# A change to a kernel

A Trainium2 kernel in Tile for eight cores. Each change is traced through the code before it is run; then its result is given, and at the end why.

## The inputs

From the reference program:

~~~python
D_MODEL = 1024
BATCH = 1
SEQ = 2048
DEPTH = 1
GRID_W = 64
CTX_LEN = 256
POOL_GROUPS = 4
POOL_GROUP_DIM = 128
POOL_WIDTH = POOL_GROUPS * POOL_GROUP_DIM
POOL_WINDOWS = (2, 4, 8, 16)
DIFF_HEADS = 4
DIFF_HEAD_DIM = 64
DIFF_WIDTH = DIFF_HEADS * 2 * DIFF_HEAD_DIM
GQA_HEADS = 8
GQA_KV_HEADS = 2
GQA_HEAD_DIM = 64
GQA_GROUP = GQA_HEADS // GQA_KV_HEADS
GQA_WIDTH = GQA_HEADS * GQA_HEAD_DIM
GQA_KV_WIDTH = GQA_KV_HEADS * GQA_HEAD_DIM
N_BRANCHES = 3
BRANCH_WIDTH = 512
IN_SPLITS = (POOL_WIDTH, POOL_WIDTH, DIFF_WIDTH, DIFF_WIDTH, DIFF_WIDTH, DIFF_WIDTH,
             GQA_WIDTH, GQA_KV_WIDTH, GQA_KV_WIDTH, GQA_WIDTH, N_BRANCHES * D_MODEL)
IN_WIDTH = 2 * POOL_WIDTH + 4 * DIFF_WIDTH + 2 * GQA_WIDTH + 2 * GQA_KV_WIDTH + N_BRANCHES * D_MODEL
ROPE_AXIS_DIM = 32
ROPE_BASE = 10000.0
Q_BLOCK = 128
NORM_EPS = 1e-6
kernel_name = "hybrid_pool_diffattn_gqa_diffusion_block"
_first_inputs = setup_float32
_narrow_inputs = setup_float32
~~~

The reference program's inputs, by name, type and shape, before any split over the cores:

~~~text
x: bfloat16 [1, 2048, 1024]
c: bfloat16 [1, 1024]
ctx: bfloat16 [1, 256, 1024]
c_ctx: bfloat16 [1024]
ada_w: bfloat16 [1, 1024, 3072]
ada_b: bfloat16 [1, 3072]
norm_g: bfloat16 [1, 1024]
w_in: bfloat16 [1, 1024, 7424]
pool_w: bfloat16 [1, 4, 128, 128]
pool_scale: bfloat16 [1, 512]
diff_q_norm: bfloat16 [1, 64]
diff_k_norm: bfloat16 [1, 64]
diff_lambda: bfloat16 [1, 4, 64]
diff_subln: bfloat16 [1, 128]
gqa_q_norm: bfloat16 [1, 64]
gqa_k_norm: bfloat16 [1, 64]
w_branch: bfloat16 [1, 3, 512, 1024]
w_out: bfloat16 [1, 1024, 1024]
~~~

## The kernel

This version passes the check below.

~~~python
import numpy as np
import concourse.bass as bass
from concourse import mybir
from concourse.kernels.custom_comms.operand import get_peer_info
from concourse.libnrt import PhysicalAddress
from concourse.replica_groups import logical_to_physical_core_id
F32 = mybir.dt.float32
BF = mybir.dt.bfloat16
FH = mybir.dt.float16
I32 = mybir.dt.int32
AF = mybir.ActivationFunctionType
OP = mybir.AluOpType
X = mybir.AxisListType.X
GROUPS = [list(range(8))]
EPS = 1e-6
ALL = ("core_a", "core_b", "hbm")
WINDOWS = (2, 4, 8, 16)
VW = 2 * 66 + 4 * 130
V1 = 132
def input_shard_spec():
    return {
        "ctx": (None, ALL, None),
        "ada_w": (None, None, ALL),
        "ada_b": (None, ALL),
    }
def _tables():
    t = np.arange(2048)
    inv = np.power(10000.0, -np.arange(0, 32, 2, dtype=np.float32) / 32.0).astype(np.float32)
    ar = (t // 64).astype(np.float32)[:, None] * inv[None]
    ac = (t % 64).astype(np.float32)[:, None] * inv[None]
    cos = np.concatenate([np.cos(ar), np.cos(ar), np.cos(ac), np.cos(ac)], 1)
    sin = np.concatenate([-np.sin(ar), np.sin(ar), -np.sin(ac), np.sin(ac)], 1)
    rope = np.stack([cos, sin], 1)
    rope = rope.reshape(8, 2, 128, 2, 64).transpose(0, 2, 1, 3, 4)
    cnt = np.zeros((4, 2048), np.float32)
    for g, w in enumerate(WINDOWS):
        left = w // 2
        right = w - 1 - left
        cnt[g] = np.minimum(t + right + 1, 2048) - np.maximum(t - left, 0)
    inv_cnt = (1.0 / cnt).reshape(4, 8, 256).transpose(1, 0, 2)
    mask = np.ones((8, 16), np.float32)
    mask[0, :8] = 0
    mask[7, 8:] = 0
    return (np.ascontiguousarray(rope.reshape(8, 128, 256), np.float32),
            np.ascontiguousarray(inv_cnt.reshape(8, 1, 1024), np.float32),
            np.ascontiguousarray(mask.reshape(8, 1, 16), np.float32))
def _route(arm, src, dst):
    base = arm.logical - arm.logical % 8
    a, b = (PhysicalAddress.from_phys(logical_to_physical_core_id(base + r, 0), node_id=0) for r in (src, dst))
    return get_peer_info(a, b)
def kernel(tc, ins, outs):
    nc = tc.nc
    V, A, G, PE, SY = nc.vector, nc.scalar, nc.gpsimd, nc.tensor, nc.sync
    out = outs[0]
    x, ctx, ada_w, ada_b = ins["x"], ins["ctx"], ins["ada_w"], ins["ada_b"]
    w_in = ins["w_in"][0].rearrange("(k p) n -> p k n", p=128)
    w_branch, w_out = ins["w_branch"], ins["w_out"]
    rope_np, cnt_np, mask_np = _tables()
    rope_d = nc.inline_tensor(rope_np, name="rope_tab")
    cnt_d = nc.inline_tensor(cnt_np, name="cnt_tab")
    mask_d = nc.inline_tensor(mask_np, name="mask_tab")
    id_d = nc.inline_tensor(np.eye(128, dtype=np.float16), name="ident_tab")
    recv = [[nc.dram_tensor(f"recv_rows{q}{h}", [7, 128, 512], BF) for h in range(2)] for q in range(2)]
    from contextlib import ExitStack
    with ExitStack() as es:
        const = es.enter_context(tc.tile_pool(name="const", bufs=1))
        sm = es.enter_context(tc.tile_pool(name="sm", bufs=4))
        wp = es.enter_context(tc.tile_pool(name="wp", bufs=6))
        pB = es.enter_context(tc.tile_pool(name="pB", bufs=3, space=bass.MemoryType.PSUM))
        pA = es.enter_context(tc.tile_pool(name="pA", bufs=1, space=bass.MemoryType.PSUM))
        es.enter_context(tc.manual_schedule(engines={mybir.EngineType.PE}))
        ee = es.enter_context(ExitStack())
        early = ee.enter_context(tc.tile_pool(name="early", bufs=1))
        wk = ee.enter_context(tc.tile_pool(name="wk", bufs=2))
        def two(name="two"):
            return pB.tile([128, 2, 512], F32, name=name, tag="s")
        def bank(name="bank", shape=(128, 512), dt=F32):
            return pB.tile(list(shape), dt, name=name, tag="s")
        cc = const.tile([128, 2, 8], BF, name="cc")
        SY.dma_start(out=cc[:, 0, :], in_=ins["c"][0].rearrange("(p k) -> p k", p=128))
        SY.dma_start(out=cc[:, 1, :], in_=ins["c_ctx"][:].rearrange("(p k) -> p k", p=128))
        aw = wp.tile([128, 8, 384], BF, name="aw", tag="wc")
        SY.dma_start(out=aw[:], in_=ada_w[0].rearrange("(p k) n -> p k n", p=128))
        ab = const.tile([1, 384], BF, name="ab")
        SY.dma_start(out=ab[:], in_=ada_b[:, :])
        xs = early.tile([48, 1024], BF, name="xs")
        SY.dma_start(out=xs[16:48, :], in_=ctx[0])
        pid = nc.sync.partition_id()
        x0 = [const.tile([128, 1024], BF, name=f"x0_{t}") for t in range(2)]
        for t in range(2):
            SY.dma_start(out=x0[t][:], in_=x[0, bass.ds(pid * 256 + t * 128, 128), :])
        SY.dma_start(out=xs[0:8, :], in_=x[0, bass.ds((pid * 256 + 2040) % 2048, 8), :])
        SY.dma_start(out=xs[8:16, :], in_=x[0, bass.ds((pid * 256 + 256) % 2048, 8), :])
        ident = const.tile([128, 128], FH, name="ident")
        SY.dma_start(out=ident[:], in_=id_d[:, :])
        RW = 1664 + 512
        rows = early.tile([1, RW], BF, name="rows")
        G.dma_start(out=rows[:, 0:1024], in_=ins["norm_g"][:, :])
        for i, nm in enumerate(("diff_k_norm", "gqa_k_norm", "diff_q_norm", "gqa_q_norm")):
            G.dma_start(out=rows[:, 1664 + 64 * i:1728 + 64 * i], in_=ins[nm][0:1, :])
        G.dma_start(out=rows[:, 1024:1536], in_=ins["pool_scale"][:, :])
        G.dma_start(out=rows[:, 1536:1664], in_=ins["diff_subln"][:, :])
        G.dma_start(out=rows[:, 1920:2176], in_=ins["diff_lambda"][0:1].rearrange("o a d -> o (a d)"))
        def wchunk(c0, n, after=None):
            if n == 512:
                w = wp.tile([128, 8, 512], BF, name="wc", tag="wc")
            else:
                w = early.tile([128, 8, n], BF, name="wn")
            if after is not None:
                V.tensor_copy(w[:, 0, 0:1], after)
            SY.dma_start(out=w[:, :, 0:n], in_=w_in[:, :, c0:c0 + n])
            return w
        ones = const.tile([128, 128], FH, name="ones")
        V.memset(ones[:], 1.0)
        onesb = const.tile([128, 128], BF, name="onesb")
        G.memset(onesb[:], 1.0)
        identb = const.tile([128, 128], BF, name="identb")
        G.tensor_copy(identb[:], ident[:])
        hls = [const.tile([128, 128], BF, name=f"hl{i}") for i in range(3)]
        for h_ in hls:
            G.memset(h_[:], 0.0)
        v_mine = const.tile([128, 2, VW], BF, name="v_mine")
        vc_mine = const.tile([32, VW], BF, name="vc_mine")
        G.memset(v_mine[:], 1.0)
        G.memset(vc_mine[:], 1.0)
        def rsqrt(ms, shape, tag):
            y = sm.tile(shape, F32, name="rs_y", tag=tag + "y")
            a = sm.tile(shape, F32, name="rs_a", tag=tag + "a")
            V.tensor_single_scalar(a[:].bitcast(I32), ms.bitcast(I32), 1, op=OP.logical_shift_right)
            V.tensor_scalar(out=y[:].bitcast(I32), in0=a[:].bitcast(I32), scalar1=-1.0, scalar2=float(0x5F3759DF), op0=OP.mult, op1=OP.add)
            for _ in range(2):
                V.tensor_mul(out=a[:], in0=y[:], in1=y[:])
                V.scalar_tensor_tensor(out=a[:], in0=a[:], scalar=-0.5, in1=ms, op0=OP.mult, op1=OP.mult)
                V.scalar_tensor_tensor(out=y[:], in0=a[:], scalar=1.5, in1=y[:], op0=OP.add, op1=OP.mult)
            return y
        th = sm.tile([128, 2, 8], F32, name="c_th")
        A.activation(th[:], cc[:], AF.Tanh, scale=0.5)
        V.tensor_scalar(out=th[:], in0=th[:], scalar1=1.0, scalar2=0.5, op0=OP.add, op1=OP.mult)
        cact = const.tile([128, 8, 2], FH, name="cact")
        V.tensor_mul(out=cact[:].rearrange("p k v -> p v k"), in0=th[:], in1=cc[:])
        adap = bank("adap")
        for j in range(3):
            for k in range(8):
                PE.matmul(adap[:, 2 * j:2 * j + 2], lhsT=aw[:, k, j * 128:(j + 1) * 128], rhs=cact[:, k, :], start=(k == 0), stop=False)
            PE.matmul(adap[:, 2 * j:2 * j + 2], lhsT=ab[0:1, j * 128:(j + 1) * 128], rhs=ones[0:1, 0:2], start=False, stop=True)
        ada_mine = const.tile([128, 6], F32, name="ada_mine")
        V.tensor_copy(ada_mine[:], adap[:, 0:6])
        ada = const.tile([128, 8, 6], F32, name="ada")
        w_dk = wchunk(1536, 512, after=ada_mine[:, 0:1])
        w_gkv = wchunk(3584, 256)
        rope = early.tile([128, 2, 2, 64], F32, name="rope")
        SY.dma_start(out=rope[:], in_=rope_d[bass.ds(pid, 1), :, :].rearrange("o p (t s d) -> (o p) t s d", t=2, s=2))
        w_dv = wchunk(2048, 512)
        w_dq = wchunk(1024, 512)
        w_gq = wchunk(3072, 512)
        hmask = const.tile([128, 16], F32, name="hmask")
        SY.dma_start(out=hmask[:], in_=mask_d[bass.ds(pid, 1), 0, :].to_broadcast([128, 16]))
        with tc.collective(replica_groups=GROUPS, shared_outs=[ada[:]], sems=1) as cc1:
            inc = cc1.remote_dma_broadcast_einops(ada[:], ada_mine[:], remote_sem=cc1.sems[0], repeat="R p f -> S p R f")
            cc1.wait_inc(cc1.sems[0], inc, acquire=[ada[:]])
        mod = ada[:].rearrange("p r (j v) -> p (r j) v", v=2)
        ss = const.tile([128, 3], F32, name="ss")
        G.memset(ss[:], 1.0)
        xr = ((x0[0], 128), (x0[1], 128), (xs, 48))
        for i, (t_, P) in enumerate(xr):
            sq = wk.tile([128, 1024], BF, name="sq", tag="sq")
            if i == 1:
                V.scalar_tensor_tensor(out=sq[:P], in0=t_[:], scalar=1.0, in1=t_[:], op0=OP.mult, op1=OP.mult, accum_out=ss[:P, i:i + 1])
            else:
                A.activation(sq[:P], t_[:], AF.Square, accum_out=ss[:P, i:i + 1])
        ms = sm.tile([128, 3], F32, name="ms")
        V.tensor_scalar(out=ms[:], in0=ss[:], scalar1=1.0 / 1024, scalar2=EPS, op0=OP.mult, op1=OP.add)
        rs = rsqrt(ms[:], [128, 3], "x")
        xn = []
        for i, (t_, P) in enumerate(xr):
            n_ = early.tile([P, 1024], FH, name=f"xn{i}")
            V.tensor_scalar_mul(out=n_[:], in0=t_[:], scalar1=rs[:P, i:i + 1])
            xn.append(n_)
        colp = bank("colp")
        for k in range(13):
            PE.matmul(colp[:, k:k + 1], lhsT=rows[0:1, k * 128:(k + 1) * 128], rhs=ones[0:1, 0:1], start=True, stop=True)
        cols = const.tile([128, 13], F32, name="cols")
        V.tensor_copy(cols[:], colp[:, 0:13])
        brp = bank("brp")
        PE.matmul(brp[:], lhsT=ones[0:1, :], rhs=rows[0:1, 1664:2176], start=True, stop=True)
        gf = early.tile([128, 4, 64], F32, name="gf")
        dl = const.tile([128, 4, 64], F32, name="dl")
        A.copy(gf[:, 0:2, :], brp[:, 0:128].rearrange("p (a d) -> p a d", d=64))
        A.activation(gf[:, 2:4, :], brp[:, 128:256].rearrange("p (a d) -> p a d", d=64), AF.Copy, scale=0.125)
        A.copy(dl[:], brp[:, 256:512].rearrange("p (a d) -> p a d", d=64))
        ra = early.tile([128, 4, 2, 64], FH, name="ra")
        rb = early.tile([128, 4, 2, 64], FH, name="rb")
        gs = early.tile([128, 4, 64], F32, name="gs")
        gv4 = gf[:].rearrange("p n (b s i) -> p (n b) s i", s=2, i=16)
        gs4 = gs[:].rearrange("p n (b s i) -> p (n b) s i", s=2, i=16)
        for s in range(2):
            G.tensor_copy(gs4[:, :, s, :], gv4[:, :, 1 - s, :])
        for n in range(4):
            G.tensor_tensor(out=ra[:, n], in0=rope[:, :, 0, :], in1=gf[:, None, n, :].to_broadcast([128, 2, 64]), op=OP.mult)
            G.tensor_tensor(out=rb[:, n], in0=rope[:, :, 1, :], in1=gs[:, None, n, :].to_broadcast([128, 2, 64]), op=OP.mult)
        sc1 = const.tile([128, 2, 8], F32, name="sc1")
        for v in range(2):
            V.scalar_tensor_tensor(out=sc1[:, v, :], in0=mod[:, 8:16, v], scalar=1.0, in1=cols[:, 0:8], op0=OP.add, op1=OP.mult)
        hT = const.tile([128, 8, 304], FH, name="hT")
        for k2 in range(4):
            hp = pB.tile([128, 2, 512], FH, name="hp", tag="s")
            for j in range(2):
                ks = slice((2 * k2 + j) * 128, (2 * k2 + j + 1) * 128)
                PE.transpose(hp[:, j, 0:128], xn[0][:, ks], ident[:])
                PE.transpose(hp[:, j, 128:256], xn[1][:, ks], ident[:])
                PE.transpose(hp[:, j, 256:304], xn[2][:, ks], ident[0:48, 0:48])
            for j in range(2):
                k = 2 * k2 + j
                if j:
                    A.activation(hT[:, k, 0:272], hp[:, j, 0:272], AF.Identity, scale=sc1[:, 0, k:k + 1], bias=mod[:, k, 0:1])
                else:
                    V.tensor_scalar(out=hT[:, k, 0:272], in0=hp[:, j, 0:272], scalar1=sc1[:, 0, k:k + 1], scalar2=mod[:, k, 0:1], op0=OP.mult, op1=OP.add)
                V.tensor_scalar(out=hT[:, k, 272:304], in0=hp[:, j, 272:304], scalar1=sc1[:, 1, k:k + 1], scalar2=mod[:, k, 1:2], op0=OP.mult, op1=OP.add)
        def proj(dst, P, lo, w, n, c0=0):
            for k in range(8):
                PE.matmul(dst, lhsT=hT[:, k, lo:lo + P], rhs=w[:, k, c0:c0 + n], start=(k == 0), stop=(k == 7))
        def rotate(src, P, heads, t, tag):
            nh = sum(n for n, _ in heads)
            raw = wk.tile([128, 640], FH, name="raw", tag="raw")
            sq = wk.tile([128, 640], F32, name="hsq", tag="hsq")
            w = nh * 64
            A.copy(raw[:P, 0:w], src)
            A.activation(sq[:P, 0:w], src, AF.Square)
            r = wk.tile([128, 640], FH, name="rot", tag=tag)
            t2 = wk.tile([128, 640], FH, name="ht2", tag="ht2")
            h0 = 0
            for n, kind in heads:
                a = raw[:P, h0 * 64:(h0 + n) * 64]
                d = r[:P, h0 * 64:(h0 + n) * 64]
                b = t2[:P, h0 * 64:(h0 + n) * 64]
                a3, d3 = (z.rearrange("p (h d) -> p h d", d=64) for z in (a, d))
                if t is None:
                    V.tensor_mul(out=d3, in0=a3, in1=gf[:P, None, kind, :].to_broadcast([P, n, 64]))
                else:
                    V.tensor_mul(out=d3, in0=a3, in1=ra[:P, None, kind, t, :].to_broadcast([P, n, 64]))
                    a5, b5 = (z.rearrange("p (h b s i) -> p h b s i", b=2, s=2, i=16) for z in (a, b))
                    r5 = rb[:P, kind, t, :].rearrange("p (b s i) -> p b s i", s=2, i=16)
                    for s in range(2):
                        G.tensor_tensor(out=b5[:, :, :, s, :], in0=a5[:, :, :, 1 - s, :], in1=r5[:, None, :, s, :].to_broadcast([P, n, 2, 16]), op=OP.mult)
                h0 += n
            return sq, r, t2
        def sums(sq, P, nh, dst):
            V.reduce_sum(dst, sq[:P, 0:nh * 64].rearrange("p (h d) -> p h d", d=64), axis=X)
        kT_mine = const.tile([128, 5, 288], FH, name="kT_mine")
        hk = const.tile([128, 3, 10], F32, name="hk")
        G.memset(hk[:], 1.0)
        krows = ((272, 32, None, 256), (0, 128, 0, 0), (128, 128, 1, 128))
        kr = []
        for i, (lo, P, t, col) in enumerate(krows):
            p = two("kp")
            proj(p[:P, 0, :], P, lo, w_dk, 512)
            proj(p[:P, 1, 0:128], P, lo, w_gkv, 128)
            sq, r, t2 = rotate(p[:P].rearrange("p a b -> p (a b)")[:, 0:640], P, ((8, 0), (2, 1)), t, f"rk{i}")
            sums(sq, P, 10, hk[:P, i, :])
            if t is not None:
                V.tensor_add(out=r[:P], in0=r[:P], in1=t2[:P])
            kr.append(r)
        V.tensor_scalar(out=hk[:], in0=hk[:], scalar1=1.0 / 64, scalar2=EPS, op0=OP.mult, op1=OP.add)
        rk = rsqrt(hk[:].rearrange("p a b -> p (a b)"), [128, 30], "k")
        def keys_out():
            kns = []
            for i, (lo, P, t, col) in enumerate(krows):
                kn = wk.tile([128, 640], FH, name="kn", tag="kn")
                V.tensor_mul(out=kn[:P].rearrange("p (h d) -> p h d", d=64), in0=kr[i][:P].rearrange("p (h d) -> p h d", d=64), in1=rk[:P, 10 * i:10 * i + 10, None].to_broadcast([P, 10, 64]))
                kp = bank("kt", (128, 5, 128), FH)
                for b in range(5):
                    PE.transpose(kp[:, b, 0:P], kn[:P, b * 128:(b + 1) * 128], ident[0:P, 0:P])
                A.copy(kT_mine[:, :, col:col + P], kp[:, :, 0:P])
        def values(lo, P, dst):
            p = two("vp")
            proj(p[:P, 0, :], P, lo, w_dv, 512)
            proj(p[:P, 1, 0:128], P, lo, w_gkv, 128, 128)
            A.copy(dst[:, V1:VW].rearrange("p (h d) -> p h d", d=130)[:, :, 0:128], p[:P, 0, :].rearrange("p (h d) -> p h d", d=128))
            A.copy(dst[:, 0:V1].rearrange("p (h d) -> p h d", d=66)[:, :, 0:64], p[:P, 1, 0:128].rearrange("p (h d) -> p h d", d=64))
        values(0, 128, v_mine[:, 0, :])
        values(128, 128, v_mine[:, 1, :])
        values(272, 32, vc_mine[:])
        keys_out()
        kT = const.tile([128, 8, 5, 288], FH, name="kT")
        v_all = const.tile([128, 8, 2, VW], BF, name="v_all")
        vc_all = const.tile([128, 2, VW], BF, name="vc_all")
        with tc.collective(replica_groups=GROUPS, shared_outs=[kT[:], v_all[:], vc_all[:]], sems=3) as c2:
            i0 = c2.remote_dma_broadcast_einops(kT[:].rearrange("p r b t -> p r (b t)"), kT_mine[:].rearrange("p b t -> p (b t)"), remote_sem=c2.sems[0], repeat="R p f -> S p R f")
            i2 = c2.remote_dma_broadcast_einops(v_all[:].rearrange("p r b t -> p r (b t)"), v_mine[:].rearrange("p b t -> p (b t)"), remote_sem=c2.sems[1], repeat="R p f -> S p R f")
            i1 = sum(c2.remote_dma_broadcast_einops(vc_all[:, j, :], vc_mine[16 * j:16 * j + 16, :], remote_sem=c2.sems[2], repeat="R p f -> S (R p) f") for j in range(2))
            c2.wait_inc(c2.sems[0], i0, acquire=[kT[:]])
            c2.wait_inc(c2.sems[1], i2, acquire=[v_all[:]])
            c2.wait_inc(c2.sems[2], i1, acquire=[vc_all[:]])
        kc = const.tile([128, 5, 2, 128], FH, name="kc")
        for b in range(5):
            V.tensor_copy(kc[:, b, :, :].rearrange("p j (r i) -> p j r i", i=16), kT[:, :, b, 256:288].rearrange("p r (j i) -> p j r i", i=16))
        qT = const.tile([128, 8, 256], FH, name="qT")
        hq = const.tile([128, 2, 2, 8], F32, name="hq")
        qr, qns = [], []
        for a, (w, kind) in enumerate(((w_dq, 2), (w_gq, 3))):
            for t in range(2):
                p = two("qp")
                proj(p[:, 0, :], 128, t * 128, w, 512)
                sq, r, t2 = rotate(p[:, 0, :], 128, ((8, kind),), t, f"rk{t}")
                sums(sq, 128, 8, hq[:, a, t, :])
                V.tensor_add(out=r[:, 0:512], in0=r[:, 0:512], in1=t2[:, 0:512])
                qr.append(r)
            hqa = hq[:, a].rearrange("p t h -> p (t h)")
            V.tensor_scalar(out=hqa, in0=hqa, scalar1=1.0 / 64, scalar2=EPS, op0=OP.mult, op1=OP.add)
            rq = rsqrt(hqa, [128, 16], "q")
            for t in range(2):
                qn = early.tile([128, 512], FH, name=f"qn{a}{t}")
                src = qr[2 * a + t][:, 0:512]
                rr = rq[:, 8 * t:8 * t + 8]
                if a == 0:
                    V.tensor_mul(out=qn[:, 0:512].rearrange("p (h d) -> p h d", d=64), in0=src.rearrange("p (h d) -> p h d", d=64), in1=rr[:, :, None].to_broadcast([128, 8, 64]))
                else:
                    for s in range(2):
                        V.tensor_mul(out=qn[:, 0:512].rearrange("p (h s d) -> p s h d", s=2, d=64)[:, s], in0=src.rearrange("p (s h d) -> p s h d", s=2, d=64)[:, s], in1=rr[:, 4 * s:4 * s + 4, None].to_broadcast([128, 4, 64]))
                qns.append((a, t, qn))
        def queries_out():
            for a, t, qn in qns:
                kp = bank("qt", (128, 4, 128), FH)
                for b in range(4):
                    PE.transpose(kp[:, b, :], qn[:, b * 128:(b + 1) * 128], ident[:])
                A.copy(qT[:, 4 * a:4 * a + 4, t * 128:(t + 1) * 128], kp[:])
        sg = const.tile([128, 12, 256], FH, name="sg")
        tg = const.tile([128, 24, 256], FH, name="tg")
        wcache = {}
        def gate_proj(p, w, hf):
            for j in range(2):
                b = 2 * hf + j
                for k in range(8):
                    PE.matmul(p[:, j * 256:(j + 1) * 256], lhsT=w[:, k, b * 128:(b + 1) * 128], rhs=hT[:, k, 0:256], start=(k == 0), stop=(k == 7))
        w_sg = [wchunk(c0, 512) for c0 in (512, 2560, 3840)]
        icnt = const.tile([128, 4, 256], F32, name="icnt")
        pw = const.tile([128, 4, 128], BF, name="pw")
        def silu_gate(br, hf, pool):
            p = bank("gate")
            gate_proj(p, w_sg[br], hf)
            tt = pool.tile([128, 512], FH, name="gth", tag="gth")
            A.activation(tt[:], p[:], AF.Tanh, scale=0.5)
            V.scalar_tensor_tensor(out=sg[:, br * 4 + 2 * hf:br * 4 + 2 * hf + 2, :].rearrange("p b t -> p (b t)"), in0=tt[:], scalar=1.0, in1=p[:], op0=OP.add, op1=OP.mult)
        def merge_gate(c6, hf):
            c0 = 4352 + 512 * c6
            p = bank("mgate")
            gate_proj(p, wcache[c0], hf)
            A.activation(tg[:, c6 * 4 + 2 * hf:c6 * 4 + 2 * hf + 2, :].rearrange("p b t -> p (b t)"), p[:], AF.Tanh, scale=0.5)
        def load_merge(c6):
            c0 = 4352 + 512 * c6
            wcache[c0] = wchunk(c0, 512)
        silu_gate(0, 0, early)
        silu_gate(0, 1, early)
        silu_gate(1, 0, early)
        silu_gate(1, 1, early)
        queries_out()
        ee.close()
        late = es.enter_context(tc.tile_pool(name="late", bufs=1, reuse_waits="tile"))
        wk = es.enter_context(tc.tile_pool(name="wk2", bufs=2, reuse_waits="tile"))
        ptp = es.enter_context(tc.tile_pool(name="ptp", bufs=3, reuse_waits="tile"))
        gb = const.tile([128, 1024], FH, name="gb")
        def gate_row():
            p = two("gb")
            for j in range(8):
                gd = wk.tile([128, 128], FH, name="gd", tag="gd")
                V.tensor_scalar(out=gd[:], in0=ident[:], scalar1=mod[:, 16 + j, 0:1], scalar2=0.5, op0=OP.mult, op1=OP.mult)
                PE.matmul(p[:, j // 4, (j % 4) * 128:(j % 4 + 1) * 128], lhsT=ones[:], rhs=gd[:], start=True, stop=True)
            A.copy(gb[:], p[:].rearrange("p a t -> p (a t)"))
        pscale = const.tile([128, 4], F32, name="pscale")
        G.tensor_scalar(out=pscale[:], in0=cols[:, 8:12], scalar1=0.5, scalar2=1.0, op0=OP.mult, op1=OP.mult)
        subln = const.tile([128, 1], F32, name="subln")
        G.tensor_scalar(out=subln[:], in0=cols[:, 12:13], scalar1=0.8 * 0.5, scalar2=1.0, op0=OP.mult, op1=OP.mult)
        lp = sm.tile([128, 2, 64], F32, name="lp")
        V.tensor_mul(out=lp[:], in0=dl[:, 0::2, :], in1=dl[:, 1::2, :])
        ls = sm.tile([128, 2], F32, name="ls")
        V.reduce_sum(ls[:], lp[:], axis=X)
        A.activation(ls[:], ls[:], AF.Exp)
        nlam = const.tile([128, 1], F32, name="nlam")
        V.scalar_tensor_tensor(out=nlam[:], in0=ls[:, 1:2], scalar=-0.2, in1=ls[:, 0:1], op0=OP.add, op1=OP.subtract)
        G.tensor_tensor(out=hT[:, :, 256:272], in0=hT[:, :, 256:272], in1=hmask[:, None, :].to_broadcast([128, 8, 16]), op=OP.mult)
        bT = [const.tile([128, 4, 256], BF, name=f"bT{i}") for i in range(3)]
        pls = {}
        w_pool = wchunk(0, 512)
        SY.dma_start(out=icnt[:], in_=cnt_d[bass.ds(pid, 1), 0, :].to_broadcast([128, 1024]).rearrange("p (g t) -> p g t", g=4))
        SY.dma_start(out=pw[:], in_=ins["pool_w"][0].rearrange("g c d -> c g d"))
        def pool_u2(g2):
            p = two("u")
            for j in range(2):
                g = 2 * g2 + j
                for k in range(8):
                    PE.matmul(p[:, j, 0:272], lhsT=w_pool[:, k, g * 128:(g + 1) * 128], rhs=hT[:, k, 0:272], start=(k == 0), stop=(k == 7))
            for j in range(2):
                pool_u(2 * g2 + j, p[:, j, :])
        def pool_u(g, p):
            win = WINDOWS[g]
            u = late.tile([128, 272], F32, name=f"u{g}")
            A.copy(u[:, 8:264], p[:, 0:256])
            A.copy(u[:, 0:8], p[:, 256:264])
            A.copy(u[:, 264:272], p[:, 264:272])
            cur, n, s = u, 272, 1
            while s < win:
                nx = wk.tile([128, 272], F32, name="ws", tag=f"ws{s.bit_length() % 2}")
                n -= s
                G.tensor_tensor(out=nx[:, 0:n], in0=cur[:, 0:n], in1=cur[:, s:s + n], op=OP.add)
                cur, s = nx, 2 * s
            st = 8 - win // 2
            a_ = late.tile([128, 256], F32, name="pa", tag="pa")
            G.tensor_tensor(out=a_[:], in0=cur[:, st:st + 256], in1=icnt[:, g, :], op=OP.mult)
            pl = late.tile([128, 256], FH, name=f"pl{g}")
            G.tensor_tensor(out=pl[:], in0=a_[:], in1=u[:, 8:264], op=OP.subtract)
            pls[g] = pl
        def pool_mix():
            p2 = two("mix")
            for g in range(4):
                PE.matmul(p2[:, g // 2, (g % 2) * 256:(g % 2 + 1) * 256], lhsT=pw[:, g, :], rhs=pls[g][:], start=True, stop=True)
            for g in range(4):
                V.scalar_tensor_tensor(out=bT[0][:, g, :], in0=p2[:, g // 2, (g % 2) * 256:(g % 2 + 1) * 256], scalar=pscale[:, g:g + 1], in1=sg[:, g, :], op0=OP.mult, op1=OP.mult)
        ysum = late.tile([128, 2, 8, 128], F32, name="ysum")
        wb = {}
        wo = {}
        def load_wo(hf):
            wo[hf] = wp.tile([128, 8, 512], BF, name="wo", tag="wc")
            SY.dma_start(out=wo[hf][:], in_=w_out[0].rearrange("(k p) n -> p k n", p=128)[:, :, hf * 512:(hf + 1) * 512])
        def load_wb(i):
            wb[i] = wp.tile([128, 4, 1024], BF, name=f"wb{i}", tag="wc")
            SY.dma_start(out=wb[i][:], in_=w_branch[0, i].rearrange("(b p) n -> p b n", p=128))
        def branch(i, qt, dst=None):
            p = two("z")
            for m in range(8):
                for c in range(4):
                    PE.matmul(p[:, m // 4, (m % 4) * 128:(m % 4 + 1) * 128], lhsT=wb[i][:, c, m * 128:(m + 1) * 128], rhs=bT[i][:, c, qt * 128:(qt + 1) * 128], start=(c == 0), stop=(c == 3))
            for mh in range(2):
                t_ = tg[:, i * 8 + mh * 4:i * 8 + mh * 4 + 4, qt * 128:(qt + 1) * 128]
                p3 = p[:, mh, :].rearrange("p (m t) -> p m t", t=128)
                acc = ysum[:, qt, mh * 4:mh * 4 + 4, :]
                if i == 0:
                    V.scalar_tensor_tensor(out=acc, in0=t_, scalar=1.0, in1=p3, op0=OP.add, op1=OP.mult)
                else:
                    z = wk.tile([128, 4, 128], F32, name="z", tag="z")
                    V.scalar_tensor_tensor(out=z[:], in0=t_, scalar=1.0, in1=p3, op0=OP.add, op1=OP.mult)
                    if dst is None:
                        G.tensor_tensor(out=acc, in0=acc, in1=z[:], op=OP.add)
                    else:
                        V.tensor_add(out=dst[:, mh * 4:mh * 4 + 4, :], in0=acc, in1=z[:])
        ys, ress = {}, {}
        def last_branch(qt):
            ys[qt] = late.tile([128, 8, 128], BF, name="y", tag="y")
            branch(2, qt, ys[qt])
        def project_out(qt):
            res = wk.tile([128, 1024], BF, name="res", tag="res")
            p = two("res")
            for hf in range(2):
                for k in range(8):
                    PE.matmul(p[:, hf, :], lhsT=ys[qt][:, k, :], rhs=wo[hf][:, k, :], start=(k == 0), stop=(k == 7))
            out4 = out[0].rearrange("(r q p) (h n) -> q h r p n", q=2, p=128, h=2)[qt]
            for hf in range(2):
                hs = slice(hf * 512, (hf + 1) * 512)
                gy = wk.tile([128, 512], F32, name="gy", tag="z")
                V.tensor_mul(out=gy[:], in0=p[:, hf, :], in1=gb[:, hs])
                V.tensor_add(out=res[:, hs], in0=gy[:], in1=x0[qt][:, hs])
            SY.dma_start(out=out[0, qt * 128:(qt + 1) * 128, :], in_=res[:])
            rq = recv[qt]
            with tc.collective(replica_groups=GROUPS, shared_outs=[rq[0][:], rq[1][:]], sems=2, alternate_barrier_sems=True) as c3:
                for arm in tc.SwitchCoreId([mybir.EngineType.Pool], n=128):
                    rank = arm.logical % 8
                    if rank == 0:
                        total = sum(_route(arm, r, 0).peer_dma_mask.bit_count() for r in range(1, 8))
                        c3.wait_entry_barrier(synchronizes=[rq[0][:], rq[1][:]])
                        for hf in range(2):
                            c3.wait_inc(c3.sems[hf], total, acquire=[rq[hf][:]])
                            G.dma_start(out=out4[hf, 1:8], in_=rq[hf][:])
                    else:
                        to = _route(arm, rank, 0)
                        for hf in range(2):
                            c3.remote_dma(rq[hf][rank - 1], res[:, hf * 512:(hf + 1) * 512], remote_sem=c3.sems[hf], pid=to.peer_pid, routing_id=to.peer_routing_id, dma_engine_mask=to.peer_dma_mask)
        units = [(qt, blk) for qt in range(2) for blk in range(8)]
        mxs, mTs, pts, avs = {}, {}, {}, {}
        ofs, onq = {}, {}
        def key_tile(kt, kb, r):
            if kt < 16:
                return kT[r, kt // 2, kb, (kt % 2) * 128:(kt % 2) * 128 + 128]
            return kc[r, kb, kt - 16, :]
        def S(i):
            u, g = divmod(i, 5)
            qt, blk = units[u]
            kb = min(blk, 4)
            n = 512 if g < 4 else 256
            if g == 0:
                mxs[u] = sm.tile([128, 2, 5], F32, name="mx", tag="mx")
            s = two("sc")
            for m in range(2):
                r = slice(64 * m, 64 * m + 64)
                rhs = kT[r, 2 * g:2 * g + 2, kb, 0:256] if g < 4 else kc[r, kb, :, :]
                PE.matmul(s[:, m, 0:n], lhsT=qT[r, blk, qt * 128:(qt + 1) * 128], rhs=rhs, start=True, stop=True)
            V.reduce_max(mxs[u][:, :, g:g + 1], s[:, :, 0:n], axis=X)
            if g == 4:
                V.tensor_reduce(out=hls[u % 3][:, 0::64], in_=mxs.pop(u)[:], axis=X, op=OP.max, negate=True)
        def spread_max(u):
            tp = bank("tp", (128, 128), BF)
            PE.transpose(tp[:], hls[u % 3][:], identb[:])
            mTs[u] = sm.tile([128, 128], BF, name="mT", tag="mT")
            A.copy(mTs[u][:], tp[:])
        def T(i):
            u, g = divmod(i, 5)
            qt, blk = units[u]
            kb = min(blk, 4)
            nt = 4 if g < 4 else 2
            st = two("st")
            hs = [slice(0, 64), slice(64, 128)]
            for m, r in enumerate(hs):
                PE.matmul(st[:, m, 0:nt * 128].rearrange("p (j q) -> p j q", q=128), lhsT=onesb[r, :], rhs=mTs[u][r, None, :].to_broadcast([64, nt, 128]), start=True, stop=False, skip_group_check=True)
            for j in range(nt):
                for m, r in enumerate(hs):
                    PE.matmul(st[:, m, j * 128:(j + 1) * 128], lhsT=key_tile(4 * g + j, kb, r), rhs=qT[r, blk, qt * 128:(qt + 1) * 128], start=False, stop=(j == nt - 1), skip_group_check=True)
            pt = ptp.tile([128, 2, 512], BF, name="pt", tag="pt")
            A.activation(pt[:, :, 0:nt * 128], st[:, :, 0:nt * 128], AF.Exp)
            pts[i] = pt
        def AV(i):
            u, g = divmod(i, 5)
            qt, blk = units[u]
            nt = 4 if g < 4 else 2
            if g == 0:
                avs[u] = pA.tile([128, 2, 512], F32, name="av", tag="av")
            av, pt = avs[u], pts.pop(i)
            for j in range(nt):
                kt = 4 * g + j
                vt = v_all[:, kt // 2, kt % 2, :] if kt < 16 else vc_all[:, kt - 16, :]
                for m in range(2):
                    v0, w = (V1 + blk * 130, 129) if blk < 4 else (m * 66, 97)
                    for hk_ in range(2):
                        r = slice(64 * hk_, 64 * hk_ + 64)
                        PE.matmul(av[:, hk_, m * 129:m * 129 + w], lhsT=pt[r, m, j * 128:(j + 1) * 128], rhs=vt[r, v0:v0 + w], start=(kt == 0 and m == 0), stop=(kt == 17), skip_group_check=True)
        def post(u):
            qt, blk = units[u]
            w = 129 if blk < 4 else 65
            av2 = wk.tile([128, 2, 2, 129], F32, name="av2", tag="av2")
            A.copy(av2[:, :, :, 0:w], avs.pop(u)[:, :, 0:258].rearrange("p a (m e) -> p a m e", m=2)[:, :, :, 0:w])
            av = wk.tile([128, 2, 129], F32, name="avh", tag="avh")
            G.tensor_tensor(out=av[:, :, 0:w], in0=av2[:, 0, :, 0:w], in1=av2[:, 1, :, 0:w], op=OP.add)
            r_ = sm.tile([128, 2], F32, name="r_", tag="r_")
            V.reciprocal(r_[:], av[:, :, w - 1])
            if blk < 4:
                t2 = wk.tile([128, 128], F32, name="ot2", tag="ot2")
                G.tensor_scalar(out=t2[:], in0=av[:, 1, 0:128], scalar1=r_[:, 1:2], scalar2=nlam[:], op0=OP.mult, op1=OP.mult)
                if blk == 0:
                    ofs[qt] = (late.tile([128, 4, 128], F32, name="o", tag="o"), sm.tile([128, 4], F32, name="oss", tag="oss"))
                o, ss = ofs[qt]
                V.scalar_tensor_tensor(out=o[:, blk, :], in0=av[:, 0, 0:128], scalar=r_[:, 0:1], in1=t2[:], op0=OP.mult, op1=OP.add)
                sq = late.tile([128, 128], F32, name="osq", tag="osq")
                A.activation(sq[:], o[:, blk, :], AF.Square, accum_out=ss[:, blk:blk + 1])
                if blk == 3:
                    ms = sm.tile([128, 4], F32, name="oms", tag="oms")
                    V.tensor_scalar(out=ms[:], in0=ss[:], scalar1=1.0 / 128, scalar2=EPS, op0=OP.mult, op1=OP.add)
                    rs = rsqrt(ms[:], [128, 4], "o")
                    on = wk.tile([128, 512], FH, name="on", tag="on")
                    for h in range(4):
                        G.tensor_scalar(out=on[:, h * 128:(h + 1) * 128], in0=o[:, h, :], scalar1=rs[:, h:h + 1], scalar2=1.0, op0=OP.mult, op1=OP.mult)
                    onq[1, qt] = on
            else:
                if blk == 4:
                    onq[2, qt] = wk.tile([128, 512], FH, name="on", tag="on")
                on = onq[2, qt]
                for m in range(2):
                    h = blk - 4 + 4 * m
                    G.tensor_scalar(out=on[:, h * 64:(h + 1) * 64], in0=av[:, m, 0:64], scalar1=r_[:, m:m + 1], scalar2=1.0, op0=OP.mult, op1=OP.mult)
        def flip(br, qt, blocks):
            n = len(blocks)
            op_ = bank("op", (128, n, 128), FH)
            for i, c in enumerate(blocks):
                PE.transpose(op_[:, i, :], onq[br, qt][:, c * 128:(c + 1) * 128], ident[:])
            d = 1 if n == 4 else 2
            s0 = slice(blocks[0], blocks[0] + (n - 1) * d + 1, d)
            g0 = slice(br * 4 + blocks[0], br * 4 + blocks[0] + (n - 1) * d + 1, d)
            V.scalar_tensor_tensor(out=bT[br][:, s0, qt * 128:(qt + 1) * 128], in0=op_[:], scalar=(subln[:] if br == 1 else 0.5), in1=sg[:, g0, qt * 128:(qt + 1) * 128], op0=OP.mult, op1=OP.mult)
        LEAD = 8
        plan = {}
        def at(step, f, *a):
            plan.setdefault(step, []).append((f, a))
        load_merge(0)
        load_merge(1)
        load_wb(0)
        load_merge(2)
        load_merge(3)
        load_wb(1)
        load_merge(4)
        load_merge(5)
        load_wb(2)
        load_wo(0)
        load_wo(1)
        fill = [(silu_gate, 2, 0, late), (silu_gate, 2, 1, late), (pool_u2, 0), (pool_u2, 1), (gate_row,)]
        fill += [(merge_gate, c6, hf) for c6 in (0, 1) for hf in range(2)]
        fill += [(pool_mix,), (branch, 0, 0), (branch, 0, 1)]
        fill += [(merge_gate, c6, hf) for c6 in (2, 3, 4, 5) for hf in range(2)]
        fill += [(branch, 1, 0), (last_branch, 0), (project_out, 0)]
        steps = [0, 1, 2, 3] + [9 + 3 * i for i in range(len(fill))]
        for qt in range(2):
            e = 40 * qt + 19 + LEAD + 1
            at(e + 5, flip, 1, qt, (0, 1, 2, 3))
            e = 40 * qt + 29 + LEAD + 1
            at(e + 3, flip, 2, qt, (0, 2))
            e = 40 * qt + 39 + LEAD + 1
            at(e + 3, flip, 2, qt, (1, 3))
        for n, f in zip(steps, fill):
            at(n, *f)
        e = 40 + 19 + LEAD + 1
        at(e + 9, branch, 1, 1)
        e = 79 + LEAD + 1
        at(e + 5, last_branch, 1)
        at(e + 8, project_out, 1)
        if True:
            for i in range(max(plan) + 1):
                t = i - LEAD
                if 0 <= t < 80:
                    T(t)
                if i < 80:
                    S(i)
                if i >= 6 and (i - 6) % 5 == 0 and (i - 6) // 5 < 16:
                    spread_max((i - 6) // 5)
                for f, a in plan.get(i, ()):
                    f(*a)
                if 0 <= t - 1 < 80:
                    AV(t - 1)
                    if (t - 1) % 5 == 4:
                        post((t - 1) // 5)
~~~

## The check

Each version is built for the chip and then run in the instruction-level simulator with its race detector on. The run must end, and the outputs must be finite and agree with the reference within bounds. A version can fail by a data race, a semaphore race, a deadlock, NaN or inf, wrong values, a read of memory that it has not written, or a refusal by the build. The simulator fills memory that was never written with NaN and refuses most reads of bytes that still belong to an earlier tile. Tile gives a tile its slot at its first write; tiles of one tag take their slots in the order in which the code first writes them, while other ready work may be reordered; a deadlock over slots is found when the kernel is built. The race detector takes semaphore waits and drains, with what follows from them, as order. Queue order serves between TensorE's matmuls and transposes, except in the row-tile case below; on another engine it does not order a compute instruction's write after an earlier compute instruction's read, whatever the distance. It also counts as data races, when nothing orders them, two engines on one PSUM bank and 32-partition quadrant, reads included; two matmuls from different row tiles of one tiling mode into one bank and quadrant; and two Pool instructions in which different Q7 cores both read or both write the same 16 partitions, the cores being counted from each operand's start partition. A wait on an engine's compute instruction covers its earlier compute instructions. Most reads of SBUF or PSUM bytes last written under another tensor's name are refused, padding included.

## Change 1, to the kernel above

~~~diff
--- before.py
+++ after.py
@@ -150,9 +150,9 @@
         w_gkv = wchunk(3584, 256)
         rope = early.tile([128, 2, 2, 64], F32, name="rope")
         SY.dma_start(out=rope[:], in_=rope_d[bass.ds(pid, 1), :, :].rearrange("o p (t s d) -> (o p) t s d", t=2, s=2))
-        w_dv = wchunk(2048, 512)
         w_dq = wchunk(1024, 512)
         w_gq = wchunk(3072, 512)
+        w_dv = wchunk(2048, 512)
         hmask = const.tile([128, 16], F32, name="hmask")
         SY.dma_start(out=hmask[:], in_=mask_d[bass.ds(pid, 1), 0, :].to_broadcast([128, 16]))
         with tc.collective(replica_groups=GROUPS, shared_outs=[ada[:]], sems=1) as cc1:
@@ -226,7 +226,7 @@
             w = nh * 64
             A.copy(raw[:P, 0:w], src)
             A.activation(sq[:P, 0:w], src, AF.Square)
-            r = wk.tile([128, 640], FH, name="rot", tag=tag)
+            r = early.tile([128, 640], FH, name="rot", tag=tag)
             t2 = wk.tile([128, 640], FH, name="ht2", tag="ht2")
             h0 = 0
             for n, kind in heads:
@@ -277,10 +277,45 @@
             proj(p[:P, 1, 0:128], P, lo, w_gkv, 128, 128)
             A.copy(dst[:, V1:VW].rearrange("p (h d) -> p h d", d=130)[:, :, 0:128], p[:P, 0, :].rearrange("p (h d) -> p h d", d=128))
             A.copy(dst[:, 0:V1].rearrange("p (h d) -> p h d", d=66)[:, :, 0:64], p[:P, 1, 0:128].rearrange("p (h d) -> p h d", d=64))
+        qT = const.tile([128, 8, 256], FH, name="qT")
+        hq = const.tile([128, 4, 8], F32, name="hq")
+        qr = []
+        def query_rows(a, w, kind, t):
+            p = two("qp")
+            proj(p[:, 0, :], 128, t * 128, w, 512)
+            sq, r, t2 = rotate(p[:, 0, :], 128, ((8, kind),), t, f"rq{a}{t}")
+            sums(sq, 128, 8, hq[:, 2 * a + t, :])
+            V.tensor_add(out=r[:, 0:512], in0=r[:, 0:512], in1=t2[:, 0:512])
+            qr.append(r)
+        query_rows(0, w_dq, 2, 0)
+        query_rows(0, w_dq, 2, 1)
+        keys_out()
+        query_rows(1, w_gq, 3, 0)
+        query_rows(1, w_gq, 3, 1)
         values(0, 128, v_mine[:, 0, :])
         values(128, 128, v_mine[:, 1, :])
         values(272, 32, vc_mine[:])
-        keys_out()
+        hqa = hq[:].rearrange("p t h -> p (t h)")
+        V.tensor_scalar(out=hqa, in0=hqa, scalar1=1.0 / 64, scalar2=EPS, op0=OP.mult, op1=OP.add)
+        rq_ = rsqrt(hqa, [128, 32], "q")
+        qns = []
+        for a in range(2):
+            for t in range(2):
+                qn = early.tile([128, 640], FH, name="qn", tag=("rk0", "rk1", "rk2", "qn3")[2 * a + t])[:, 0:512]
+                src = qr[2 * a + t][:, 0:512]
+                rr = rq_[:, 16 * a + 8 * t:16 * a + 8 * t + 8]
+                if a == 0:
+                    V.tensor_mul(out=qn.rearrange("p (h d) -> p h d", d=64), in0=src.rearrange("p (h d) -> p h d", d=64), in1=rr[:, :, None].to_broadcast([128, 8, 64]))
+                else:
+                    for s in range(2):
+                        V.tensor_mul(out=qn.rearrange("p (h s d) -> p s h d", s=2, d=64)[:, s], in0=src.rearrange("p (s h d) -> p s h d", s=2, d=64)[:, s], in1=rr[:, 4 * s:4 * s + 4, None].to_broadcast([128, 4, 64]))
+                qns.append((a, t, qn))
+        def queries_out():
+            for a, t, qn in qns:
+                kp = bank("qt", (128, 4, 128), FH)
+                for b in range(4):
+                    PE.transpose(kp[:, b, :], qn[:, b * 128:(b + 1) * 128], ident[:])
+                A.copy(qT[:, 4 * a:4 * a + 4, t * 128:(t + 1) * 128], kp[:])
         kT = const.tile([128, 8, 5, 288], FH, name="kT")
         v_all = const.tile([128, 8, 2, VW], BF, name="v_all")
         vc_all = const.tile([128, 2, VW], BF, name="vc_all")
@@ -294,36 +329,6 @@
         kc = const.tile([128, 5, 2, 128], FH, name="kc")
         for b in range(5):
             V.tensor_copy(kc[:, b, :, :].rearrange("p j (r i) -> p j r i", i=16), kT[:, :, b, 256:288].rearrange("p r (j i) -> p j r i", i=16))
-        qT = const.tile([128, 8, 256], FH, name="qT")
-        hq = const.tile([128, 2, 2, 8], F32, name="hq")
-        qr, qns = [], []
-        for a, (w, kind) in enumerate(((w_dq, 2), (w_gq, 3))):
-            for t in range(2):
-                p = two("qp")
-                proj(p[:, 0, :], 128, t * 128, w, 512)
-                sq, r, t2 = rotate(p[:, 0, :], 128, ((8, kind),), t, f"rk{t}")
-                sums(sq, 128, 8, hq[:, a, t, :])
-                V.tensor_add(out=r[:, 0:512], in0=r[:, 0:512], in1=t2[:, 0:512])
-                qr.append(r)
-            hqa = hq[:, a].rearrange("p t h -> p (t h)")
-            V.tensor_scalar(out=hqa, in0=hqa, scalar1=1.0 / 64, scalar2=EPS, op0=OP.mult, op1=OP.add)
-            rq = rsqrt(hqa, [128, 16], "q")
-            for t in range(2):
-                qn = early.tile([128, 512], FH, name=f"qn{a}{t}")
-                src = qr[2 * a + t][:, 0:512]
-                rr = rq[:, 8 * t:8 * t + 8]
-                if a == 0:
-                    V.tensor_mul(out=qn[:, 0:512].rearrange("p (h d) -> p h d", d=64), in0=src.rearrange("p (h d) -> p h d", d=64), in1=rr[:, :, None].to_broadcast([128, 8, 64]))
-                else:
-                    for s in range(2):
-                        V.tensor_mul(out=qn[:, 0:512].rearrange("p (h s d) -> p s h d", s=2, d=64)[:, s], in0=src.rearrange("p (s h d) -> p s h d", s=2, d=64)[:, s], in1=rr[:, 4 * s:4 * s + 4, None].to_broadcast([128, 4, 64]))
-                qns.append((a, t, qn))
-        def queries_out():
-            for a, t, qn in qns:
-                kp = bank("qt", (128, 4, 128), FH)
-                for b in range(4):
-                    PE.transpose(kp[:, b, :], qn[:, b * 128:(b + 1) * 128], ident[:])
-                A.copy(qT[:, 4 * a:4 * a + 4, t * 128:(t + 1) * 128], kp[:])
         sg = const.tile([128, 12, 256], FH, name="sg")
         tg = const.tile([128, 24, 256], FH, name="tg")
         wcache = {}
@@ -421,13 +426,16 @@
         def load_wo(hf):
             wo[hf] = wp.tile([128, 8, 512], BF, name="wo", tag="wc")
             SY.dma_start(out=wo[hf][:], in_=w_out[0].rearrange("(k p) n -> p k n", p=128)[:, :, hf * 512:(hf + 1) * 512])
+        def scale_wo(hf):
+            for k in range(8):
+                G.tensor_tensor(out=wo[hf][:, k, :].bitcast(FH), in0=wo[hf][:, k, :], in1=gb[:, hf * 512:(hf + 1) * 512], op=OP.mult)
         def load_wb(i):
             wb[i] = wp.tile([128, 4, 1024], BF, name=f"wb{i}", tag="wc")
             SY.dma_start(out=wb[i][:], in_=w_branch[0, i].rearrange("(b p) n -> p b n", p=128))
         def branch(i, qt, dst=None):
             p = two("z")
             for m in range(8):
-                for c in range(4):
+                for c in ((0, 2, 1, 3) if i == 2 else range(4)):
                     PE.matmul(p[:, m // 4, (m % 4) * 128:(m % 4 + 1) * 128], lhsT=wb[i][:, c, m * 128:(m + 1) * 128], rhs=bT[i][:, c, qt * 128:(qt + 1) * 128], start=(c == 0), stop=(c == 3))
             for mh in range(2):
                 t_ = tg[:, i * 8 + mh * 4:i * 8 + mh * 4 + 4, qt * 128:(qt + 1) * 128]
@@ -448,17 +456,13 @@
             branch(2, qt, ys[qt])
         def project_out(qt):
             res = wk.tile([128, 1024], BF, name="res", tag="res")
-            p = two("res")
-            for hf in range(2):
-                for k in range(8):
-                    PE.matmul(p[:, hf, :], lhsT=ys[qt][:, k, :], rhs=wo[hf][:, k, :], start=(k == 0), stop=(k == 7))
             out4 = out[0].rearrange("(r q p) (h n) -> q h r p n", q=2, p=128, h=2)[qt]
             for hf in range(2):
+                p = bank("res")
+                for k in range(8):
+                    PE.matmul(p[:], lhsT=ys[qt][:, k, :], rhs=wo[hf][:, k, :].bitcast(FH), start=(k == 0), stop=(k == 7))
                 hs = slice(hf * 512, (hf + 1) * 512)
-                gy = wk.tile([128, 512], F32, name="gy", tag="z")
-                V.tensor_mul(out=gy[:], in0=p[:, hf, :], in1=gb[:, hs])
-                V.tensor_add(out=res[:, hs], in0=gy[:], in1=x0[qt][:, hs])
-            SY.dma_start(out=out[0, qt * 128:(qt + 1) * 128, :], in_=res[:])
+                V.tensor_add(out=res[:, hs], in0=p[:], in1=x0[qt][:, hs])
             rq = recv[qt]
             with tc.collective(replica_groups=GROUPS, shared_outs=[rq[0][:], rq[1][:]], sems=2, alternate_barrier_sems=True) as c3:
                 for arm in tc.SwitchCoreId([mybir.EngineType.Pool], n=128):
@@ -473,6 +477,7 @@
                         to = _route(arm, rank, 0)
                         for hf in range(2):
                             c3.remote_dma(rq[hf][rank - 1], res[:, hf * 512:(hf + 1) * 512], remote_sem=c3.sems[hf], pid=to.peer_pid, routing_id=to.peer_routing_id, dma_engine_mask=to.peer_dma_mask)
+            SY.dma_start(out=out[0, qt * 128:(qt + 1) * 128, :], in_=res[:])
         units = [(qt, blk) for qt in range(2) for blk in range(8)]
         mxs, mTs, pts, avs = {}, {}, {}, {}
         ofs, onq = {}, {}
@@ -526,7 +531,7 @@
                 kt = 4 * g + j
                 vt = v_all[:, kt // 2, kt % 2, :] if kt < 16 else vc_all[:, kt - 16, :]
                 for m in range(2):
-                    v0, w = (V1 + blk * 130, 129) if blk < 4 else (m * 66, 97)
+                    v0, w = (V1 + blk * 130, 129) if blk < 4 else (m * 66, 65)
                     for hk_ in range(2):
                         r = slice(64 * hk_, 64 * hk_ + 64)
                         PE.matmul(av[:, hk_, m * 129:m * 129 + w], lhsT=pt[r, m, j * 128:(j + 1) * 128], rhs=vt[r, v0:v0 + w], start=(kt == 0 and m == 0), stop=(kt == 17), skip_group_check=True)
@@ -536,12 +541,14 @@
             av2 = wk.tile([128, 2, 2, 129], F32, name="av2", tag="av2")
             A.copy(av2[:, :, :, 0:w], avs.pop(u)[:, :, 0:258].rearrange("p a (m e) -> p a m e", m=2)[:, :, :, 0:w])
             av = wk.tile([128, 2, 129], F32, name="avh", tag="avh")
-            G.tensor_tensor(out=av[:, :, 0:w], in0=av2[:, 0, :, 0:w], in1=av2[:, 1, :, 0:w], op=OP.add)
+            V.tensor_add(out=av[:, :, 0:w], in0=av2[:, 0, :, 0:w], in1=av2[:, 1, :, 0:w])
             r_ = sm.tile([128, 2], F32, name="r_", tag="r_")
             V.reciprocal(r_[:], av[:, :, w - 1])
             if blk < 4:
+                r2 = sm.tile([128, 1], F32, name="r2", tag="r2")
+                V.tensor_mul(out=r2[:], in0=r_[:, 1:2], in1=nlam[:])
                 t2 = wk.tile([128, 128], F32, name="ot2", tag="ot2")
-                G.tensor_scalar(out=t2[:], in0=av[:, 1, 0:128], scalar1=r_[:, 1:2], scalar2=nlam[:], op0=OP.mult, op1=OP.mult)
+                A.activation(t2[:], av[:, 1, 0:128], AF.Copy, scale=r2[:])
                 if blk == 0:
                     ofs[qt] = (late.tile([128, 4, 128], F32, name="o", tag="o"), sm.tile([128, 4], F32, name="oss", tag="oss"))
                 o, ss = ofs[qt]
@@ -554,7 +561,7 @@
                     rs = rsqrt(ms[:], [128, 4], "o")
                     on = wk.tile([128, 512], FH, name="on", tag="on")
                     for h in range(4):
-                        G.tensor_scalar(out=on[:, h * 128:(h + 1) * 128], in0=o[:, h, :], scalar1=rs[:, h:h + 1], scalar2=1.0, op0=OP.mult, op1=OP.mult)
+                        A.activation(on[:, h * 128:(h + 1) * 128], o[:, h, :], AF.Copy, scale=rs[:, h:h + 1])
                     onq[1, qt] = on
             else:
                 if blk == 4:
@@ -562,7 +569,7 @@
                 on = onq[2, qt]
                 for m in range(2):
                     h = blk - 4 + 4 * m
-                    G.tensor_scalar(out=on[:, h * 64:(h + 1) * 64], in0=av[:, m, 0:64], scalar1=r_[:, m:m + 1], scalar2=1.0, op0=OP.mult, op1=OP.mult)
+                    A.activation(on[:, h * 64:(h + 1) * 64], av[:, m, 0:64], AF.Copy, scale=r_[:, m:m + 1])
         def flip(br, qt, blocks):
             n = len(blocks)
             op_ = bank("op", (128, n, 128), FH)
@@ -602,6 +609,8 @@
             at(e + 3, flip, 2, qt, (1, 3))
         for n, f in zip(steps, fill):
             at(n, *f)
+        at(20, scale_wo, 0)
+        at(20, scale_wo, 1)
         e = 40 + 19 + LEAD + 1
         at(e + 9, branch, 1, 1)
         e = 79 + LEAD + 1
~~~

### Trace

1. The diff, in order.
- `w_dv` loads after `w_gq` (tag `wc`, 6 slots of 8192 B).
- `rotate`'s `r` moves from `wk` (2 slots) to `early` (1 slot).
- Query projections become `query_rows` (tags `rq00` to `rq11`) before `values`; `keys_out()` comes between them; `hq` is `[128,4,8]`; one rsqrt of 32 columns; `qn` reuses tags `rk0`–`rk2` and a new `qn3`. The old block after the collective goes.
- `scale_wo` is new: Pool rewrites `wo` in place as fp16 times `gb`.
- `branch` 2 takes c in the order 0, 2, 1, 3.
- `project_out` takes one bank per half, without `gy`; the own-rows store follows the collective.
- AV width goes from 97 to 65 for GQA.
- `post` moves Pool work to Vector and Scalar, with a new `r2`.
- `scale_wo` is planned twice at step 20.

2. Weight slots. First writes run: aw, dk, dq, gq, dv, sg0, sg1, sg2, pool, m0, m1, wb0, m2, m3, wb1, m4, m5, wb2, wo0, wo1. sg1 needs one release (aw), sg2 two (dk after the key projections), and pool, m0 and m1 need dq, gq and dv, all finished before the gates on PE. PE order never asks for sg1 before aw and dk are done. No cycle here.

3. Single-slot `r`. Keys use rk0, rk1 and rk2 once each; queries use four tags of their own. `qn` for (0,0) takes rk0 again; its earlier occupant is last read by `V.tensor_mul(out=kn[:P]...`, traced earlier in `keys_out()`. The third `kn` (2 slots) needs the first one's transposes. Those follow only `query_rows(0, ...)` on PE, whose banks are freed by `A.copy(raw...)` and the Square; `raw`, `hsq` and `ht2` are freed by Vector and Pool reads of key data. Nothing there waits for a `qn`, so the slots resolve.

4. Are all bytes of `qn` read also written under its name? The tile is 640 wide and cut to 0:512. For a=0 the 8×64 multiply fills 512; for a=1, s=0 and s=1 fill the alternating halves of four 128-blocks. Transposes read b*128 for b in 0..3, ending at 512. The unwritten tail is never read.

5. `hq` indices: `sums` writes row 2a+t, i.e. flat 16a+8t, and `rr` reads `16 * a + 8 * t` for 8 columns. All 32 columns are written before the scale. `hk` and `rk` are untouched between their use and `keys_out()`.

6. PSUM: `pB` has 3 slots of two banks and `pA` two banks, 8 in all. Key transposes use 5·128·2 = 1280 B of one bank. The new order only permutes users of tag `s`; each is freed by engines that need no later PE instruction.

7. Space, padded to 32 B per partition. `const` 105152, `wp` 49152, `sm` 1728×4 = 6912: 161216. Early phase: `early` 33024 (eight 1280-byte slots among it), `wk` 8448×2 = 16896, total 211136. Late phase: `late` 21248, `wk2` 11200×2 = 22400, `ptp` 6144, total 211008. The limit is about 208 KiB (about 212,800), so about 1,700 B remain. The old early phase comes to 212032, which is more than the new peak.

8. `scale_wo`: operands are SBUF, so Pool may touch them; 2-byte in, 2-byte out at the same address, one element to one element. The eight k slices are disjoint, and every operand starts at partition 0, so each Q7 core keeps its own partitions. `gb` is written by `A.copy(gb[:]...` in `gate_row`, fill index 4, step 9, before step 20. Tile sees the accesses through the same tiles, bitcast or not.

9. Could it deadlock? wo1 is load 20; with six slots it needs fourteen earlier tiles freed, up to m3. m3's last reader is `merge_gate` (3,1), fill index 15, step 9+33 = 42. Pool may therefore stand at `scale_wo(1)` until PE reaches step 42. Between 20 and 42 PE needs: pool_mix at 24, whose `pls` Pool work was traced at steps 2 and 3; branches 0, which use Vector only; flips at 33 and 41, fed by `post`, which now holds no `G.` line. Pool's next work is the add in `branch(1,0)`, step 57. No loop closes, even with Pool strictly in code order.

10. Arithmetic: (y·wo)·gb equals y·(wo·gb) because gb depends only on the output column. fp16 rounding is finer than bf16 for normal values; products small enough to be subnormal carry tiny absolute errors beside `x0`. Mixed bf16 and fp16 matmul operands occur already in `gate_proj` (bf16 `w`, fp16 `hT`). Each half reads the rewritten bytes through `.bitcast(FH)`, and both qt use the once-scaled weights: `scale_wo` is planned once per half.

11. `project_out`: each half is a full bank of 512 fp32, started at k=0. `V.tensor_add` has one PSUM input and one SBUF input, which the Trainium skill's PSUM page allows. Is the moved store a race on `out`? It writes rows 0–127 or 128–255 (r=0), while rank 0's Pool DMA writes `out4[hf, 1:8]`, r from 1 up: disjoint. `res` is only read by both it and the remote DMA, and two `res` slots serve two uses.

12. Branch 2 order: c begins at 0 (start) and ends at 3 (stop); each m group finishes before the next start clears the bank's bits. The sum is the same four products.

13. AV at 65 columns: m=0 writes 0..64, m=1 129..193, in one bank per `hk_`. The start flag at kt 0, m 0 clears that bank's bits, so m=1 overwrites first, then adds, as the skill's PSUM page describes. The value block is 64 plus a one at column 64 (memset 1.0, stride 66). `post` copies exactly w=65 columns per m. The two 64-row tiles keep to separate banks. Nothing reads columns 65..96.

14. `post`: av2 to av on Vector; `r2` = r_·nlam, `nlam` written before the loop. `A.activation(..., AF.Copy, scale=r2[:])` takes a `[128,1]` scale, which the ScalarE page lists as a pointer operand; bias stays immediate. `on` tag: on(1,0) is written at step 28 and read by flip at 33; on(2,0) from 33 on; on(1,1) comes at 68, after both flips' releases. The writer's engine changes but the tile accesses remain tracked.

15. Weighing: no data race, stale read or slot loop follows from the printed lines. The riskiest new access is Pool's in-place rewrite of `wo`, closed by `rhs=wo[hf][:, k, :].bitcast(FH)` reading the same tile and by step 9's order. Residual doubt lies in the builder's treatment of a pointer scale with Copy and in the margin of about 1,700 B. The forecast is that it passes.

Verdict before the run: it passes the check (chance of passing: 85 in 100).

### Result

The version passed the check.

## Why change 1 passed

A near version read memory that it had not written, or went out of bounds:

~~~text
concourse.bass_interp.WorkerFailure: Worker process crashed during simulation: 1 (exit code 1), 2 (exit code 1), 3 (exit code 1), 4 (exit code 1), 5 (exit code 1), 6 (exit code 1), 7 (exit code 1), 8 (exit code 1)
Worker 1 raised RuntimeError: Attempt to read data for sbuf tensor gb_759 (id: 108) accessed memory that's uninitialized
(The other workers' errors are in this exception's `raised`, and on stderr.)
~~~

From that version to this one:

~~~diff
--- before.py
+++ after.py
@@ -427,4 +427,5 @@
             wo[hf] = wp.tile([128, 8, 512], BF, name="wo", tag="wc")
             SY.dma_start(out=wo[hf][:], in_=w_out[0].rearrange("(k p) n -> p k n", p=128)[:, :, hf * 512:(hf + 1) * 512])
+        def scale_wo(hf):
             for k in range(8):
                 G.tensor_tensor(out=wo[hf][:, k, :].bitcast(FH), in0=wo[hf][:, k, :], in1=gb[:, hf * 512:(hf + 1) * 512], op=OP.mult)
@@ -609,4 +610,6 @@
         for n, f in zip(steps, fill):
             at(n, *f)
+        at(20, scale_wo, 0)
+        at(20, scale_wo, 1)
         e = 40 + 19 + LEAD + 1
         at(e + 9, branch, 1, 1)
~~~

The most fragile access is the Pool read of `gb` in `scale_wo`. `gb` has one writer, `A.copy(gb[:], ...)` inside `gate_row`, and that function runs only when the plan calls it.

In the near version the multiply by `gb` sat at the end of `load_wo`. The calls `load_wo(0)` and `load_wo(1)` stand before the loop that executes the plan, so all sixteen reads, eight per call, were issued before any write of `gb` existed in code order. Tile derives a read's wait from accesses already issued, so there was nothing to wait for. The run reported that `gb_759` "accessed memory that's uninitialized". The message names the tensor but no instruction; the reader is this multiply, since no other line of that version reads `gb` (`project_out` no longer does) and the two differing hunks move nothing else.

This version leaves only the load in `load_wo` and adds `at(20, scale_wo, 0)` and `at(20, scale_wo, 1)`. `gate_row` is entry 4 of `fill`, counted from 0, so it lands on step 9. The write is therefore issued first and the read waits for it. `project_out` reads `wo` at steps 63 and 96, after the rewrite.

The deciding rule, that a read must be issued after the write it needs, follows from the check's statement on unwritten memory and from the code's order. The near version on a chip: not run.

The trace in hindsight. The forecast was right. Step 8 decided it: it found the writer of `gb` in `gate_row`, put it at step 9, and put the reader at step 20. It did not say what an earlier call would cause; the near version's message supplies that.

The byte totals recount to 211136 and 211008 against about 212,800, and m3's last reader does fall on step 42.

The pass settles step 15's two doubts as far as build and simulator go: the pointer scale with `AF.Copy` is accepted, and the margin of about 1,700 B suffices. It also bears out step 9, since a slot deadlock would have been found at the build. No run on a chip is shown.

To carry over. When a multiply by a computed tile is folded into a weight-load helper, check where the helper is called, not where it is defined: the call that writes the tile must come earlier in the executed plan than the call that reads it.
